# A change to a kernel

A Trainium2 kernel in raw Bass. Each change is traced through the code before it is run; then its result is given, and at the end why.

## The inputs

From the reference program:

~~~python
D_MODEL = 1024
BATCH = 1
SEQ = 512
DEPTH = 2
HEAD_DIM = 64
ATTN_HEADS = 8
ATTN_KV_HEADS = 2
ATTN_GROUP = ATTN_HEADS // ATTN_KV_HEADS
WINDOW = 128
ATTN_BLOCK = 128
ROPE_THETA = 10000.0
RET_HEADS = 4
RET_DK = 64
RET_DV = 64
RET_CHUNK = 128
GLA_HEADS = 4
GLA_DK = 32
GLA_DV = 64
GLA_CHUNK = 64
GLA_GATE_RANK = 16
GLA_GATE_NORMALIZER = 16.0
EPS = 1e-6
ATTN_W = ATTN_HEADS * HEAD_DIM
RET_W = RET_HEADS * RET_DV
GLA_W = GLA_HEADS * GLA_DV
D_MIX = ATTN_W + RET_W + GLA_W
IN_SIZES = (
    ATTN_HEADS * HEAD_DIM, ATTN_KV_HEADS * HEAD_DIM, ATTN_KV_HEADS * HEAD_DIM, ATTN_W,
    RET_HEADS * RET_DK, RET_HEADS * RET_DK, RET_HEADS * RET_DV, RET_W,
    GLA_HEADS * GLA_DK, GLA_HEADS * GLA_DK, GLA_HEADS * GLA_DV, GLA_W,
    GLA_GATE_RANK,
)
D_IN = sum(IN_SIZES)
IN_SPLITS = [int(s) for s in np.cumsum(IN_SIZES)[:-1]]
GRID_W = 64
CTX_LEN = 256
Q_BLOCK = 128
NEG_INF = -1e30
A_Q_HEADS = 8
A_KV_HEADS = 2
A_GROUP = A_Q_HEADS // A_KV_HEADS
B_HEADS = 8
def setup_inputs(seed=0):
    out = dict(first_inputs(seed))
    for name, value in second_inputs(seed + 1).items():
        if name != "x":
            out[name + "_2"] = value
    return out
def setup_inputs(seed=0):
    import zlib
    import numpy as np
    out = dict(_drawn_inputs(seed))
    spreads = {}
    factors = {'b_mod': 2.86,
     'pre_norm_gain': 3.553,
     'post_norm_gain': 6.371,
     'attn_sinks': 8.0,
     'gla_gate_b': 8.0,
     'gla_norm_gain': 8.0,
     'ev_sink_2': 8.0,
     'ev_q_norm_2': 6.237,
     'od_qk_norm_2': 8.0,
     'od_lambda_2': 8.0,
     'od_subln_2': 2.746}
    for name, (base, spread) in spreads.items():
        noise = np.random.default_rng([zlib.crc32(name.encode()), seed]).standard_normal(out[name].shape)
        drawn = base * np.exp(spread * noise) if base else spread * noise
        out[name] = __import__('jax').numpy.asarray(drawn.astype(out[name].dtype))
    for name, factor in factors.items():
        out[name] = (out[name] * factor).astype(out[name].dtype)
    return out
~~~

## The kernel

This version passes the check below. Parts that the changes do not touch are left out, as marked.

~~~python
from contextlib import ExitStack
import math
import numpy as np
import concourse.bass as bass
from concourse import mybir
F32 = mybir.dt.float32
F32R = mybir.dt.float32r
BF16 = mybir.dt.bfloat16
I32 = mybir.dt.int32
U32 = mybir.dt.uint32
ALU = mybir.AluOpType
ACT = mybir.ActivationFunctionType
AX = mybir.AxisListType.X
P = 128
D = 1024
KT = D // P
S = 512
CTX = 256
XT = S // P
CT = CTX // P
TOK = S + CTX
DEPTH = 2
EPS = 1e-6
NEG = -1e30
HALF = 512
# ... lines 26 to 32 left out
EV_IN, OD_IN = 1184, 2304
# ... lines 34 to 36 left out
    at, cols = 0, {}
# ... lines 38 to 57 left out
    src, dst = np.arange(P)[:, None], np.arange(P)[None, :]
# ... lines 59 to 82 left out
    tok = np.arange(S)
# ... lines 84 to 96 left out
    def __init__(self, sem):
        self.sem, self.planned = sem, 0
    def plan(self, n):
        before = self.planned
        self.planned += n
        return before
class Steps:
    def __init__(self, eng, sem):
        self.eng, self.sem, self.n = eng, sem, 0
# ... lines 106 to 109 left out
    def chain(self, ins):
        self.eng.wait_ge(self.sem, self.mark(ins))
def build(nc, a, out):
    with ExitStack() as ctx:
# ... lines 114 to 116 left out
        def at(name, shape, dt, offset):
            assert offset + int(np.prod(shape[1:])) * mybir.dt.size(dt) <= room, (name, offset)
            return nc.alloc_sbuf_tensor_at(name, shape, dt, offset=base + offset)
# ... lines 120 to 125 left out
            def take(name, shape, dt=F32):
                t = at(name, shape, dt, where[0])
                where[0] += (int(np.prod(shape[1:])) * mybir.dt.size(dt) + 31) // 32 * 32
                return t
            take.where = where
            return take
        def signal(name):
            return Signal(ctx.enter_context(nc.semaphore(name)))
        ps = ctx.enter_context(nc.psum_tensor("ps", [P, 8, HALF], F32))
        X = static("x_tokens", [P, XT + CT, D])
        ht_at = place[0]
        HT = static("h_transposed", [P, 2, KT, TOK], F32R)
# ... lines 138 to 154 left out
        minus_half = static("minus_half", [P, 32])
# ... lines 156 to 163 left out
        take = region(arena)
# ... lines 165 to 167 left out
        take = region(arena)
# ... lines 169 to 171 left out
        dve_s = act_s = pool_s = None
        load_in = signal("inputs_landed")
# ... lines 174 to 186 left out
        def sp_waits_phase(sp, n):
            assert not (n and flows(schedule[n - 1]))
            sp.wait_ge(phase_done.sem, 4 * sum(not flows(p) for p in schedule[:n]))
# ... lines 190 to 317 left out
            def __init__(self, jobs, other_loads):
                self.jobs, self.other_loads = jobs, other_loads
# ... lines 320 to 338 left out
        sq_ready, ms_ready, rstd_ready, xn_ready = (signal(n) for n in ("squares_ready", "meansq_ready", "rstd_ready", "xn_ready"))
        ht_turned, ht_high, ht_full, ht_low = (signal(n) for n in ("ht_turned", "ht_high", "ht_full", "ht_low"))
# ... lines 341 to 351 left out
        class NormTransposed:
# ... lines 353 to 386 left out
            def vector(self, dve):
                for g, (kt, r, tiles) in enumerate(self.groups):
                    n = len(tiles) * P
                    dve.wait_ge(ht_turned.sem, self.t0 + g + 1)
                    if g >= 2:
                        dve.wait_ge(ht_low.sem, self.g0 + g - 1)
                    dve.tensor_scalar(h_full[:, g % 2, 0:n], ps[:, g % 8, 0:n], mod_cols[:, self.scale, kt, r:r + 1],
                                      mod_cols[:, self.shift, kt, r:r + 1], ALU.mult, ALU.add).then_inc(ht_full.sem, 1)
            def gpsimd(self, pool):
# ... lines 396 to 399 left out
                for g, (kt, r, tiles) in enumerate(self.groups):
                    n = len(tiles) * P
                    hi = HT[:, 0, kt, tiles[0] * P:tiles[0] * P + n]
                    pool.wait_ge(ht_full.sem, self.f0 + g + 1)
                    pool.wait_ge(ht_high.sem, self.h0 + g + 1)
                    pool.tensor_tensor(HT[:, 1, kt, tiles[0] * P:tiles[0] * P + n], h_full[:, g % 2, 0:n], hi.bitcast(F32),
                                       ALU.subtract).then_inc(ht_low.sem, 1)
            def tensor(self, pe):
                for g, (kt, r, tiles) in enumerate(self.groups):
                    if g >= 8:
                        pe.wait_ge(ht_full.sem, self.f0 + g - 7)
                    for i, t in enumerate(tiles):
                        if kt == 0:
                            pe.wait_ge(xn_ready.sem, self.x0 + t + 1)
                        ins = pe.transpose(ps[:, g % 8, i * P:(i + 1) * P], xn[:, t, kt * P:(kt + 1) * P], ident)
                    ins.then_inc(ht_turned.sem, 1)
            def sync(self, sp):
                if self.sp:
# ... lines 418 to 425 stand in the diff
                assert len(self.groups) % KT == 0
                n = len(self.groups) - len(ready)
                self.t0 = ht_turned.plan(n)
                self.h0, self.g0 = ht_high.plan(len(self.groups)), ht_low.plan(len(self.groups))
                self.bank_signal = ht_low
                self.bank_done = {i % 8: self.g0 + len(ready) + i + 1 for i in range(n)}
            def tensor(self, pe):
                for g, (kt, tiles) in enumerate(self.groups[len(self.ready):]):
                    if g >= 8:
                        pe.wait_ge(ht_low.sem, self.g0 + len(self.ready) + g - 7)
# ... lines 436 to 438 left out
            def views(self, g, kt, tiles):
                hi, lo = (HT[:, s, kt, tiles[0] * P:(tiles[-1] + 1) * P] for s in range(2))
# ... lines 441 to 444 left out
            def scalar(self, act):
                for _ in range(2):
                    weights_high(act, *self.prime)
                for g, (kt, tiles) in enumerate(self.groups):
# ... lines 449 to 460 stand in the diff
            def sync(self, sp):
                pass
        acc_ready, acc_free = signal("acc_ready"), signal("acc_free")
        class Linear:
            def __init__(self, w, chunks, dst, mods=()):
                self.w, self.chunks, self.dst = w, chunks, dst
                self.mods = list(mods) + [[]] * (len(chunks) - len(mods))
                self.a0 = acc_ready.plan(sum(len(t) - 1 for _, _, t in chunks))
                self.f0 = acc_free.plan(sum(len(t) for _, _, t in chunks))
                self.w0 = w_used.plan(4 * len(chunks))
                self.residual = None
                self.source = schedule[-1]
                self.beside = {"dve": {}, "act": {}, "pool": {}}
            def wait_copied(self, eng, c):
                eng.wait_ge(acc_free.sem, self.f0 + sum(len(t) for _, _, t in self.chunks[:c + 1]))
# ... lines 476 to 484 left out
            def scalar(self, act):
# ... lines 486 to 501 left out
                if self.residual:
                    T = self.residual.T
# ... lines 504 to 514 left out
            def tensor(self, pe):
                first = 0
                for (c0, n, tiles), jobs in zip(self.chunks, self.mods):
                    for q in range(4):
                        w = weights_use(pe, 2, n)
                        for i, t in enumerate(tiles, first):
# ... lines 521 to 524 left out
                            for j in range(2):
                                kt = 2 * q + j
# ... lines 527 to 556 left out
        class Residual:
            def __init__(self, gates, last=False):
                self.gates, self.T, self.last = gates, len(gates), last
                self.q0, self.r0, self.x0 = sq_ready.plan(self.T), rstd_ready.plan(self.T), x_added.plan(self.T)
                self.y0 = y_gated.plan(self.T)
                schedule[-1].residual = self
            def square(self, act, t, junk):
                if t:
                    act.wait_ge(sq_ready.sem, self.q0 + t)
                act.activation(junk, Y[:, t, :], ACT.Square, accum_out=sumsq[:, 0, t:t + 1]).then_inc(sq_ready.sem, 1)
# ... lines 567 to 569 left out
            def vector(self, dve):
                for step in range(self.T + 1):
# ... lines 572 to 575 left out
                    if t >= 0:
                        dve.wait_ge(y_gated.sem, self.y0 + t + 1)
                        dve.wait_ge(rstd_ready.sem, self.r0 + t + 1)
                        dve.scalar_tensor_tensor(out=X[:, t, :], in0=Y[:, t, :], scalar=rstd[:, t:t + 1], in1=X[:, t, :],
                                                 op0=ALU.mult, op1=ALU.add).then_inc(x_added.sem, 1)
            def tensor(self, pe):
                pass
            def scalar(self, act):
# ... lines 584 to 594 stand in the diff
                self.blocks = [len(x["values"]) for x in steps]
                self.wide = max(self.blocks) > 4
                self.slots = 3 if self.wide else 6
                self.lag = len(probs) - 1
                self.has_join = [x["kind"] == "joined" for x in steps]
                self.b = {s: s.plan(2 * n) for s in (s_scored, s_max, s_exp)}
                self.b.update({s: s.plan(n) for s in (s_arg, s_sunk, s_inv, s_summed, s_out)})
# ... lines 602 to 607 stand in the diff
                self.rounds = [[(i, min(4, m - i)) for i in range(0, m, 4)] for m in turned]
                self.turn0 = [sum(len(r) for r in self.rounds[:s]) for s in range(n + 1)]
                self.b[s_turned] = s_turned.plan(self.turn0[n])
                self.kept = []
                for s, rounds in enumerate(self.rounds):
# ... lines 613 to 618 left out
                    self.kept.append([(sem, sem.plan(1) + 1) for sem in ((s_kept_a, s_kept_v)[v] for v in by[:len(rounds)])])
# ... lines 620 to 633 left out
            def wait(self, eng, s, count):
                if count > 0:
                    eng.wait_ge(s.sem, self.b[s] + count)
# ... lines 637 to 682 left out
            def sum(self, pe, s):
                x, nb, probs_t = self.steps[s], self.blocks[s], self.probs_t[s % len(self.probs_t)]
# ... lines 685 to 717 left out
            def keep(self, eng, sig, s, r):
# ... lines 719 to 721 left out
                self.wait(eng, s_turned, self.turn0[s] + r + 1)
                self.wait(eng, s_summed, s - len(self.probs_t) + 1)
                src = ps[:, self.turn_bank(r), 0:count * P]
                dst = self.probs_t[s % len(self.probs_t)][:, first * P:(first + count) * P]
                (eng.activation(dst, src, ACT.Copy) if sig is s_kept_a else eng.tensor_copy(dst, src)).then_inc(sig.sem, 1)
            def exponent(self, act, s, i):
                u, w = 2 * s + i, self.width(s)
                r = u % 16
                self.wait(act, s_max, u + 1)
                if i == 0 and s >= len(self.probs):
                    self.wait(act, s_turned, self.turn0[s - len(self.probs) + 1])
                if i == 0 and s >= 8:
                    self.wait(act, s_out, s - 7)
                act.activation(self.probs[s % len(self.probs)][:, i * w:(i + 1) * w], self.scores(u, w), ACT.Exp,
# ... lines 736 to 743 stand in the diff
                        self.wait(act, s_inv, s)
                        act.activation(p, p, ACT.Copy, scale=self.st[:, 5, r:r + 1]).then_inc(s_norm_b.sem, 1)
                    if 0 <= t < n:
# ... lines 747 to 752 left out
                    if s < n:
                        self.exponent(act, s, 1)
                        if self.steps[s]["sink"] is not None:
                            r = 2 * s % 16
                            self.wait(act, s_arg, s + 1)
                            act.activation(self.st[:, 3, r:r + 2], self.st[:, 1, r:r + 2], ACT.Exp).then_inc(s_sunk.sem, 1)
            def maximum(self, dve, s, heads):
                u, w, m = 2 * s + heads[0], self.width(s), len(heads)
                r = u % 16
                self.wait(dve, s_scored, u + m)
# ... lines 763 to 768 left out
                sink = self.steps[s]["sink"]
# ... lines 770 to 774 left out
            def inverse(self, dve, s):
                st, r = self.st, 2 * s % 16
                self.wait(dve, s_exp, 2 * s + 2)
                total = st[:, 2, r:r + 2]
                if self.steps[s]["sink"] is not None:
                    self.wait(dve, s_sunk, s + 1)
                    dve_s.chain(dve.tensor_tensor(st[:, 4, r:r + 2], total, st[:, 3, r:r + 2], ALU.add))
                    total = st[:, 4, r:r + 2]
                dve.reciprocal(st[:, 5, r:r + 2], total).then_inc(s_inv.sem, 1)
            def join(self, dve, s):
                st, r = self.st, 2 * s % 16
                w, probs = self.width(s), self.probs[s % len(self.probs)]
# ... lines 787 to 791 left out
            def finish(self, dve, s):
# ... lines 793 to 796 left out
                    ins = dve.tensor_scalar(x["dst"], sums, self.st[:, 5, r:r + 1], None, ALU.mult)
                elif x["kind"] == "gated":
                    self.wait(dve, s_norm, 2 * s + 2)
                    ins = dve.tensor_tensor(x["dst"], sums, x["other"], ALU.mult)
                else:
                    ins = dve.tensor_copy(x["dst"], sums)
                ins.then_inc(s_out.sem, 1)
            def vector(self, dve):
                n = len(self.steps)
                for loop in range(n + self.lag + 1):
# ... lines 807 to 818 left out
                    if 0 <= t < n:
                        for r in range(len(self.rounds[t])):
                            self.keep(dve, s_kept_v, t, r)
# ... lines 822 to 831 stand in the diff
                        self.wait(pool, s_inv, s + 1)
                        for i in range(1 + self.gated):
# ... lines 834 to 839 stand in the diff
            w = groups * 2 * half
            v = lambda z: z.rearrange("p (h w) -> p h w", w=w)
# ... lines 842 to 855 left out
        class Pieces:
            def __init__(self, groups, pool=None):
# ... lines 858 to 868 left out
            def tensor(self, pe):
                for g, group in enumerate(self.groups):
# ... lines 871 to 874 left out
                    for op in group["ops"]:
                        if op[0] == "turn":
                            _, m, col, src = op
# ... lines 878 to 900 left out
                            ins = eng.tensor_scalar(dst, src, group["scale"], None, ALU.mult)
# ... lines 902 to 913 left out
        class Work:
            def __init__(self, act=None, dve=None, pool=None, sp=None):
                none = lambda eng: None
                self.scalar, self.vector, self.gpsimd, self.sync = act or none, dve or none, pool or none, sp or none
            def tensor(self, pe):
                pass
# ... lines 920 to 945 left out
            def wait(self, eng, s, n):
                if n > 0:
                    eng.wait_ge(s.sem, self.b[s] + n)
# ... lines 949 to 1098 left out
        def heads_view(z, h):
            return z.rearrange("p (h d) -> p h d", h=h)
# ... lines 1101 to 1105 left out
        take = region(arena)
# ... lines 1107 to 1114 left out
        take = region(aux_at)
# ... lines 1116 to 1121 left out
        small = region(small_at)
        pos_i, pos_f = small("positions_int", [P, XT], I32), small("positions", [P, XT])
        sinks = small("sinks", [P, 8])
        neg_sinks = small("neg_sinks", [P, 8])
        stats = small("attention_stats", [P, 7, 16])
# ... lines 1127 to 1129 left out
        headsq = small("head_squares", [P, 64])
        headms = small("head_meansq", [P, 64])
        headr = small("head_rstd", [P, 64])
        half64 = small("minus_half64", [P, 64])
        gla_decay = small("gla_chunk_decay", [P, 8])
# ... lines 1135 to 1141 stand in the diff
        neg_lam = small("neg_lambda", [P, 1])
        lam_exp = small("lambda_exps", [P, 2])
        lambda_summed, lambda_exped = signal("lambda_summed"), signal("lambda_exped")
        assert small.where[0] <= small_at + SMALL, small.where[0] - small_at
        take = region(ht_at)
# ... lines 1147 to 1155 left out
        take = region(ht_at)
        B = take("gla_log_decay_sums", [P, S])
# ... lines 1158 to 1165 left out
        take = region(levels_at)
# ... lines 1167 to 1170 left out
        def tok(t):
            return slice(t * P, (t + 1) * P)
        schedule = []
# ... lines 1174 to 1181 left out
            def sp(eng):
                for dst, src in early:
                    eng.dma_start(dst, src, allow_slow_non_contiguous=True).then_inc(early_landed.sem, 16)
            def act(eng):
                eng.wait_ge(early_landed.sem, 16 * len(early))
                for cond, r, raw in ((0, 0, 0), (0, 1, 0), (1, 0, 1), (1, 1, 2)):
                    eng.activation(c_act[:, cond, :, r], c_raw[:, raw, :], ACT.Silu)
            def dve(eng):
                eng.memset(mod_bias[:, :, :].rearrange("p b n -> p (b n)"), 0.0).then_inc(mod_ready.sem, 1)
                eng.memset(minus_half[:, :], -0.5)
                eng.memset(half64[:, :], -0.5)
                eng.memset(headsq[:, :], 1.0)
                eng.memset(headms[:, :], 1.0)
                eng.wait_ge(early_landed.sem, 16 * len(early))
                eng.tensor_copy(identb[:, :], ident)
# ... lines 1197 to 1247 left out
            def sp(eng):
                if l:
                    sp_waits_phase(eng, barrier)
                for dst, src in small_loads:
                    eng.dma_start(dst, src, allow_slow_non_contiguous=True).then_inc(load_in.sem, 16)
            def dve(eng):
                eng.wait_ge(load_in.sem, loaded)
                eng.tensor_scalar(neg_sinks[:, :], sinks[:, :], -1.0, None, ALU.mult)
                if l == 0:
                    eng.tensor_copy(window[:, :], c1t("window"))
# ... lines 1258 to 1312 left out
            def dve(eng):
                for pair in range(2):
                    v = lambda z: z[:, pair, :].rearrange("p (t n) -> p t n", n=P)
                    eng.tensor_tensor(v(qdT), v(qrT), c1t("rqdecay")[:, pair * P:(pair + 1) * P].unsqueeze(1).to_broadcast([P, XT, P]), ALU.mult)
            def pool(eng):
                eng.memset(ret_s[:, 0], 0.0)
                for t in range(XT):
                    eng.tensor_tensor(heads_view(ret_k[:, t], 4), heads_view(P1[:, t, RK:RV], 4),
                                      c1t("rkdecay").unsqueeze(2).to_broadcast([P, 4, 64]), ALU.mult)
# ... lines 1322 to 1332 left out
            def dve(eng):
                for t in range(XT - 1):
                    for pair in range(2):
                        ins = eng.scalar_tensor_tensor(out=ret_s[:, t + 1, pair], in0=ret_s[:, t, pair], scalar=c1t("rchunk")[:, pair:pair + 1],
                                                       in1=ret_u[:, t, pair], op0=ALU.mult, op1=ALU.add)
                    dve_s.chain(ins)
# ... lines 1339 to 1348 left out
            def dve(eng):
                eng.tensor_scalar(z_min, z_t, gate_b[:, 0:1], 0.0, ALU.add, ALU.min)
            schedule.append(Work(dve=dve))
            def act(eng):
                act_s.chain(eng.activation(z_abs, z_t, ACT.Abs, bias=gate_b[:, 0:1]))
                act_s.chain(eng.activation(z_exp, z_abs, ACT.Exp, scale=-1.0))
                eng.activation(z_t, z_exp, ACT.Ln, bias=1.0)
            def dve(eng):
                for h in range(4):
                    eng.tensor_scalar(g_qh[:, h], gqT[:, :], c1t("gheads")[:, h:h + 1], None, ALU.mult)
# ... lines 1359 to 1366 left out
            def dve(eng):
                b = chunk_view(B[:, :])
                eng.tensor_tensor(chunk_view(dist), b, b[:, :, GLA_C - 1:GLA_C].to_broadcast([P, 8, GLA_C]), ALU.subtract)
            def act(eng):
                eng.activation(fac2, B[:, :], ACT.Exp, scale=1.0 / GATE_NORM)
                eng.activation(gla_decay[:, :], B[:, GLA_C - 1::GLA_C], ACT.Exp, scale=1.0 / GATE_NORM)
# ... lines 1373 to 1386 left out
            def dve(eng):
                for c in range(7):
                    dve_s.chain(eng.scalar_tensor_tensor(out=gla_s[:, c + 1], in0=gla_s[:, c], scalar=gla_decay[:, c:c + 1], in1=gla_u[:, c],
                                                         op0=ALU.mult, op1=ALU.add))
# ... lines 1391 to 1417 left out
            def pool(eng):
                for i in range(2):
                    c = slice(16 * i, 16 * i + 16)
                    eng.wait_ge(ms_ready.sem, m0 + i + 1)
                    eng.tensor_tensor(headr[:, c], headms[:, c], half64[:, c], ALU.pow).then_inc(rstd_ready.sem, 1)
                for t in range(XT):
                    g = heads_view(P1[:, t, GG:GG + 256], 4)
                    ins = eng.tensor_tensor(g, g, gla_gains[:, l, :].unsqueeze(1).to_broadcast([P, 4, 64]), ALU.mult)
                ins.then_inc(rstd_ready.sem, 1)
# ... lines 1427 to 1433 left out
            def __init__(self):
                n = len(LEVELS)
                self.b = {s: s.plan(n) for s in (g_sub, g_ref, g_fac, g_ql, g_kl)}
                self.b[g_mm], self.b[g_cp] = g_mm.plan(n + 1), g_cp.plan(n + 1)
            def wait(self, eng, s, n):
                if n > 0:
                    eng.wait_ge(s.sem, self.b[s] + n)
# ... lines 1441 to 1502 left out
        take = region(arena)
        PE_ = take("proj_even", [P, XT + CT, EV_IN])
        rope_tmp_even = at("rope_tmp_even", [P, 640], F32, take.where[0])
        cqT, ckvT = take("latent_q_t", [P, 2, TOK]), take("latent_kv_t", [P, TOK])
        w_uq, w_ukv = take("w_uq", [P, 2, D * 3 // 4]), take("w_ukv", [P, D])
# ... lines 1508 to 1515 stand in the diff
        probs2_t = [take(f"att_probs_t_two{i}", [P, 2 * TOK]) for i in range(2)]
        assert take.where[0] <= ht_end
        take = region(ht_at)
# ... lines 1519 to 1521 left out
        vb = take("latent_values", [P, XT + CT, HALF])
        kbT, qbT = take("latent_k_t", [96, 4, TOK]), take("latent_q_heads_t", [96, 4, TOK])
        assert take.where[0] <= ht_end, (take.where[0], ht_end)
        take = region(arena)
        PO = take("proj_odd", [P, XT + CT, OD_IN])
        rope_tmp_odd = take("rope_tmp_odd", [P, 640])
        take = region(ht_at)
# ... lines 1529 to 1534 stand in the diff
        def spread(steps, n):
            out, short = [], steps[n:]
# ... lines 1537 to 1547 left out
        def tables(width, t):
            return (c2t(f"cos{width}")[:, t * width:(t + 1) * width], c2t(f"sin{width}")[:, t * width:(t + 1) * width])
        def prelude_even():
# ... lines 1551 to 1558 left out
            def sp(eng):
                sp_waits_phase(eng, barrier)
                for dst, src in small_loads:
                    eng.dma_start(dst, src, allow_slow_non_contiguous=True).then_inc(load_in.sem, 16)
            def dve(eng):
                eng.wait_ge(load_in.sem, loaded)
                eng.tensor_scalar(neg_sinks[:, :], sinks[:, :], -1.0, None, ALU.mult)
                eng.tensor_copy(window[:, :], c2t("window"))
            return sp, dve
        def layer_even():
            g = lambda i: a["norm_g_2"][0, i]
# ... lines 1570 to 1611 stand in the diff
            for kv in range(2):
                groups += both(lambda t: PE_[:, t, 512 + 64 * kv:576 + 64 * kv],
                               [(0, 64, lambda c, kv=kv: kaT[0:64, kv, c]), (0, 64, lambda c, kv=kv: kaT[64:P, kv, c])])
                groups += both(lambda t: PE_[:, t, 768 + P * kv:768 + P * (kv + 1)], [(0, P, lambda c, kv=kv: cqT[:, kv, c])],
                               scale=qn_col[:, kv:kv + 1])
# ... lines 1617 to 1619 left out
            for t in allt:
# ... lines 1621 to 1623 left out
                for j in range(4):
                    kv = j // 2
                    v0 = 640 + 64 * kv
                    steps.append(dict(q=[qaT[half, j, tok(t)] for half in HALVES],
                                      keys=[[(kaT[half, kv, b * P:(b + n) * P], c) for b, n, c in key_runs(blocks)] for half in HALVES],
                                      masks=masks, values=[[PE_[:, b, v0:v0 + 64]] * 2 for b in blocks], sink=2 * j, kind="plain",
# ... lines 1630 to 1635 stand in the diff
            for t in allt:
                groups.append(dict(ops=[("product", (0, P), 0, HALF, [(ckvT[:, tok(t)], w_kv[:, :, 64:128])])], dsts=[(0, P, vb[:, t, :])]))
                groups.append(dict(ops=[("product", (0, P), 0, 256, [(cqT[:, k, tok(t)], w_q[:, k, :, 64:96]) for k in range(2)])],
                                   dsts=[(0, P, qpe[:, t, :])]))
            schedule.append(Pieces(groups))
            tmp_q = at("rope_tmp_latent", [P, 256], F32, ht_at)
            def dve(eng):
                for t in range(XT):
                    x = qpe[:, t, :]
                    dve_s.chain(rotate(eng, dve_s, x, x, *tables(32, t), 8, 2, 8, tmp_q))
# ... lines 1646 to 1657 stand in the diff
                schedule.append(Pieces(groups))
                steps = []
                for t in allt:
# ... lines 1661 to 1681 left out
        def layer_odd():
            g = lambda i: a["norm_g_2"][1, i]
            small_loads = [
# ... lines 1685 to 1691 stand in the diff
                sp_waits_phase(eng, barrier)
                for dst, src in small_loads:
                    eng.dma_start(dst, src, allow_slow_non_contiguous=True).then_inc(load_in.sem, 16)
            schedule.append(NormTransposed(True, 4, 5, (2, HALF), sp))
            allt, xt = range(XT + CT), range(XT)
# ... lines 1697 to 1699 left out
            linear = schedule[-1]
            parts = [(t, 0, 10) if t < XT else (t, 8, 10) for t in allt]
            m0, r0 = ms_ready.plan(1), rstd_ready.plan(4)
            def lambda_sums(eng):
                eng.wait_ge(load_in.sem, loaded)
# ... lines 1705 to 1707 left out
                eng.tensor_reduce(lam_sum[:, :], lam_prod[:, :, :], AX, ALU.add).then_inc(lambda_summed.sem, 1)
# ... lines 1709 to 1715 left out
            def head_squares(eng):
                linear.wait_copied(eng, 1)
# ... lines 1718 to 1763 left out
            for t in xt:
                for j in range(4):
                    kv = j // 2
                    v0, d0 = 640 + 64 * kv, 1792 + j * P
                    steps.append(dict(q=[qcT[half, j, tok(t)] for half in HALVES], keys=keys_of(kcT, kv), masks=[],
                                      values=[[PO[:, b, v0:v0 + 64]] * 2 for b in allt], sink=None, kind="plain", dst=PO[:, t, j * P:(j + 1) * P]))
# ... lines 1770 to 1791 stand in the diff
            schedule.append(FeedForward(a["ffn_w_in_2"][1], a["ffn_w_out_2"][1], XT))
            schedule.append(Residual([2] * XT, last=True))
# ... lines 1794 to 1799 left out
        schedule.append(Work(act=lambda eng: eng.wait_ge(x_landed.sem, 16 * XT)))
# ... lines 1801 to 1806 left out
        def _(sp):
# ... lines 1808 to 1814 left out
        def _(pe):
# ... lines 1816 to 1820 left out
        def _(act):
            nonlocal act_s
            act_s = Steps(act, act_step.sem)
# ... lines 1824 to 1828 left out
        def _(dve):
            nonlocal dve_s
            dve_s = Steps(dve, dve_step.sem)
# ... lines 1832 to 1836 left out
        def _(pool):
            nonlocal pool_s
            pool_s = Steps(pool, pool_step.sem)
# ... lines 1840 to 1847 left out
def lay_out(nc, inputs):
    arrays, args = {}, {}
    tables = {"static": static_constants(), "one": block_one_constants(), "two": block_two_constants()}
# ... lines 1851 to 1864 left out
~~~

## The check

Each version is built for the chip and then run in the instruction-level simulator with its race detector on. The run must end, and the outputs must be finite and agree with the reference within bounds. A version can fail by a data race, a semaphore race, a deadlock, NaN or inf, wrong values, a read of memory that it has not written, or a refusal by the build. The simulator fills memory that was never written with NaN and refuses most reads of bytes that still belong to an earlier tile.

## Change 1, to the kernel above

~~~diff
--- before.py
+++ after.py
@@ -418,8 +418,8 @@
                     self.sp(sp)
         class MixTransposed:
             prime = (2, HALF)
-            def __init__(self, src, tiles, ready):
-                self.src, self.ready, self.T = src, ready, tiles
+            def __init__(self, src, tiles, ready, gain=None):
+                self.src, self.ready, self.T, self.gain = src, ready, tiles, gain
                 kinds = [range(0, XT), range(XT, tiles)][:1 + (tiles > XT)]
                 self.groups = [(kt, range(tiles)) for kt in range(len(ready))]
                 self.groups += [(kt, kind) for kt in range(len(ready), KT) for kind in kinds]
@@ -449,12 +449,17 @@
                     src, hi, lo = self.views(g, kt, tiles)
                     if g >= len(self.ready):
                         act.wait_ge(ht_turned.sem, self.t0 + g - len(self.ready) + 1)
-                    act.activation(hi, src, ACT.Copy).then_inc(ht_high.sem, 1)
+                    scale = 1.0 if g < len(self.ready) or self.gain is None else self.gain
+                    act.activation(hi, src, ACT.Copy, scale=scale).then_inc(ht_high.sem, 1)
             def vector(self, dve):
                 for g, (kt, tiles) in enumerate(self.groups):
                     src, hi, lo = self.views(g, kt, tiles)
                     dve.wait_ge(ht_high.sem, self.h0 + g + 1)
-                    dve.tensor_tensor(lo, src, hi.bitcast(F32), ALU.subtract).then_inc(ht_low.sem, 1)
+                    if g < len(self.ready) or self.gain is None:
+                        ins = dve.tensor_tensor(lo, src, hi.bitcast(F32), ALU.subtract)
+                    else:
+                        ins = dve.scalar_tensor_tensor(out=lo, in0=src, scalar=self.gain, in1=hi.bitcast(F32), op0=ALU.mult, op1=ALU.subtract)
+                    ins.then_inc(ht_low.sem, 1)
             def gpsimd(self, pool):
                 for _ in range(2):
                     weights_low(pool, *self.prime)
@@ -584,11 +589,12 @@
                 pass
             def sync(self, sp):
                 pass
-        s_scored, s_max, s_arg, s_exp, s_sunk, s_inv, s_norm, s_norm_b, s_joined, s_turned, s_kept_a, s_kept_v, s_summed, s_out = (signal("att_" + n) for n in (
-            "scored", "max", "sink_arg", "exp", "sunk", "inverse", "normed", "normed_b", "joined", "turned", "kept_act", "kept_dve", "summed", "out"))
+        s_scored, s_max, s_arg, s_exp, s_sunk, s_inv, s_norm, s_norm_b, s_squared, s_joined, s_turned, s_kept_a, s_kept_v, s_summed, s_out = (signal("att_" + n) for n in (
+            "scored", "max", "sink_arg", "exp", "sunk", "inverse", "normed", "normed_b", "squared", "joined", "turned", "kept_act", "kept_dve", "summed", "out"))
         class Attention:
             TURN_BANK, SUM_BANK = 7, 6
-            def __init__(self, steps, probs, probs_t, stats, neg_sinks=None, sinks=None, neg_lambda=None):
+            def __init__(self, steps, probs, probs_t, stats, neg_sinks=None, sinks=None, neg_lambda=None, squares=None):
+                self.squares = squares
                 self.steps, self.probs, self.probs_t, self.st = steps, probs, probs_t, stats
                 self.neg_sinks, self.sinks, self.neg_lambda = neg_sinks, sinks, neg_lambda
                 n = len(steps)
@@ -602,6 +608,7 @@
                 plain, joined = n - sum(self.has_join), sum(self.has_join)
                 self.gated = steps[0]["kind"] == "gated"
                 self.b[s_norm], self.b[s_joined] = s_norm.plan((1 + self.gated) * plain), s_joined.plan(joined)
+                self.b[s_squared] = s_squared.plan(joined)
                 self.b[s_norm_b] = s_norm_b.plan(0 if self.gated else plain)
                 self.order = [sum(j == k for k in self.has_join[:s]) for s, j in enumerate(self.has_join)]
                 turned = [nb if j else 2 * nb for nb, j in zip(self.blocks, self.has_join)]
@@ -736,8 +743,10 @@
                                bias=self.st[:, 0, r:r + 1], accum_out=self.st[:, 2, r:r + 1]).then_inc(s_exp.sem, 1)
             def scalar(self, act):
                 n = len(self.steps)
-                for loop in range(n + self.lag):
-                    t, s = loop - self.lag, loop
+                for loop in range(n + self.lag + 2):
+                    t, s, v = loop - self.lag, loop, loop - self.lag - 2
+                    if 0 <= v and self.squares is not None and self.has_join[v]:
+                        self.square(act, v)
                     if 1 <= s <= n and not self.gated and not self.has_join[s - 1]:
                         w, r = self.width(s - 1), (2 * s - 1) % 16
                         p = self.probs[(s - 1) % len(self.probs)][:, w:2 * w]
@@ -822,10 +831,8 @@
             def gpsimd(self, pool):
                 n, st = len(self.steps), self.st
                 for loop in range(n + 1):
-                    if loop < n and self.steps[loop]["sink"] is not None:
-                        r, h = 2 * loop % 16, self.steps[loop]["sink"]
-                        self.wait(pool, s_max, 2 * loop + 2)
-                        pool.tensor_tensor(st[:, 1, r:r + 2], st[:, 0, r:r + 2], self.sinks[:, h:h + 2], ALU.add).then_inc(s_arg.sem, 1)
+                    if not self.wide and loop < n:
+                        self.sink_arg(pool, loop)
                     s = loop - 1
                     if s >= 0 and not self.has_join[s]:
                         w, probs = self.width(s), self.probs[s % len(self.probs)]
@@ -834,6 +841,31 @@
                             r = (2 * s + i) % 16
                             p = self.steps[s]["other"][:, 64 * i:64 * i + 64] if self.gated else probs[:, i * w:(i + 1) * w]
                             pool.tensor_scalar(p, p, st[:, 5, r:r + 1], None, ALU.mult).then_inc(s_norm.sem, 1)
+                    if self.wide and loop < n:
+                        self.sink_arg(pool, loop)
+                    v = loop - self.lag - 1
+                    if v >= 0 and self.squares is not None and self.has_join[v]:
+                        self.head_norm(pool, v)
+                for v in range(n - self.lag, n):
+                    if self.squares is not None and self.has_join[v]:
+                        self.head_norm(pool, v)
+            def sink_arg(self, pool, s):
+                if self.steps[s]["sink"] is not None:
+                    st, r, h = self.st, 2 * s % 16, self.steps[s]["sink"]
+                    self.wait(pool, s_max, 2 * s + 2)
+                    pool.tensor_tensor(st[:, 1, r:r + 2], st[:, 0, r:r + 2], self.sinks[:, h:h + 2], ALU.add).then_inc(s_arg.sem, 1)
+            def head_norm(self, pool, s):
+                z, (total, ms, r, _) = self.steps[s]["dst"], self.squares
+                o = self.order[s]
+                c = slice(o, o + 1)
+                self.wait(pool, s_squared, o + 1)
+                pool_s.chain(pool.tensor_scalar(ms[:, c], total[:, c], 1.0 / P, EPS, ALU.mult, ALU.add))
+                pool_s.chain(pool.tensor_tensor(r[:, c], ms[:, c], minus_half[:, 0:1], ALU.pow))
+                pool.tensor_scalar(z, z, r[:, c], None, ALU.mult)
+            def square(self, act, s):
+                o = self.order[s]
+                self.wait(act, s_out, s + 1)
+                act.activation(self.squares[3], self.steps[s]["dst"], ACT.Square, accum_out=self.squares[0][:, o:o + 1]).then_inc(s_squared.sem, 1)
             def sync(self, sp):
                 pass
         def rotate(eng, steps, dst, src, cos, sin, heads, groups, half, tmp):
@@ -1135,7 +1167,7 @@
         qn_col = small("latent_q_gain", [P, 2])
         kvn_col = small("latent_kv_gain", [P, 1])
         qk_gain = small("qk_gain", [P, 2, 64])
-        sub_gain = small("sub_gain", [P, P])
+        sub_gain = small("sub_gain", [P, 1])
         lam_in = small("lambda_in", [P, 4, 64])
         lam_prod = small("lambda_products", [P, 2, 64])
         lam_sum = small("lambda_sums", [P, 2])
@@ -1508,8 +1540,8 @@
         qpe = take("latent_q_rope", [P, XT + CT, 256])
         EV_END = take.where[0]
         take = region(ht_at)
-        rope_p2 = take("rope_tmp_pool_two", [P, 1024])
-        norm_junk = take("latent_squares", [P, XT + CT, 384])
+        rope_p2 = at("rope_tmp_pool_two", [P, 64], F32, EV_END)
+        latent_junk = at("latent_squares", [P, 384], F32, EV_END + 4 * 64)
         take = region(ht_at)
         qaT, kaT = take("even_q_t", [P, 4, TOK]), take("even_k_t", [P, 2, TOK])
         probs2 = [take(f"att_probs_two{i}", [P, 2 * TOK]) for i in range(3)]
@@ -1529,6 +1561,7 @@
         qcT, kcT = take("odd_q_t", [P, 4, S]), take("odd_k_t", [P, 2, TOK])
         qfT, kfT = take("diff_q_t", [P, 4, S]), take("diff_k_t", [P, 4, TOK])
         probs3 = [take(f"att_probs_three{i}", [P, 2 * TOK]) for i in range(2)]
+        diff_junk = take("diff_squares", [P, P])
         probs3.append(at("att_probs_three2", [P, 2 * TOK], F32, arena + (XT + CT) * OD_IN * 4))
         probs3_t = [at(f"att_probs_t_three{i}", [P, 2 * TOK], F32, aux_at + i * 8 * TOK) for i in range(2)]
         assert take.where[0] <= ht_end
@@ -1570,42 +1603,55 @@
             schedule.append(NormTransposed(True, 0, 1, (2, HALF)))
             allt = range(XT + CT)
             jobs = mods_two(0, [(2, "gate", g(1), [0, 1]), (3, "shift", None, [2])], 2)
-            schedule.append(Linear(a["ev_w_in_2"][0], [(0, 512, allt), (512, 416, allt), (928, 256, allt)],
+            schedule.append(Linear(a["ev_w_in_2"][0], [(0, 512, allt), (768, 416, allt), (512, 256, allt)],
                                    lambda t, c0, n: PE_[:, t, c0:c0 + n], [jobs[0:2], jobs[2:4]]))
             linear = schedule[-1]
-            def rotate_qk(eng):
-                linear.wait_copied(eng, 1)
+            def rotate_q(eng):
+                linear.wait_copied(eng, 0)
                 for t in range(XT):
-                    x = PE_[:, t, 0:640]
-                    dve_s.chain(rotate(eng, dve_s, x, x, *tables(64, t), 10, 2, 16, rope_tmp_even))
-            linear.beside["dve"] = {2: [rotate_qk]}
+                    x = PE_[:, t, 0:512]
+                    dve_s.chain(rotate(eng, dve_s, x, x, *tables(64, t), 8, 2, 16, rope_tmp_even))
+            m0, r0 = ms_ready.plan(2), rstd_ready.plan(1)
+            q0 = sq_ready.plan(2)
+            def latent_squares(act):
+                linear.wait_copied(act, 1)
+                for t in allt:
+                    act.activation(latent_junk[:, 0:256], PE_[:, t, 768:1024], ACT.Square, accum_out=headsq[:, t:t + 1])
+                    ins = act.activation(latent_junk[:, 256:384], PE_[:, t, 1024:1152], ACT.Square, accum_out=headsq[:, 8 + t:9 + t])
+                ins.then_inc(sq_ready.sem, 2)
+            def latent_rotate(pool):
+                linear.wait_copied(pool, 1)
+                for t in range(XT):
+                    x = PE_[:, t, 1152:1184]
+                    pool_s.chain(rotate(pool, pool_s, x, x, *tables(32, t), 1, 2, 8, rope_p2))
+            def latent_meansq(eng):
+                eng.wait_ge(sq_ready.sem, q0 + 2)
+                eng.tensor_scalar(headms[:, 0:6], headsq[:, 0:6], 1.0 / 256, EPS, ALU.mult, ALU.add).then_inc(ms_ready.sem, 1)
+                eng.tensor_scalar(headms[:, 8:14], headsq[:, 8:14], 1.0 / 128, EPS, ALU.mult, ALU.add).then_inc(ms_ready.sem, 1)
+            def latent_rstd(pool):
+                pool.wait_ge(ms_ready.sem, m0 + 2)
+                pool.tensor_tensor(headr[:, 0:16], headms[:, 0:16], half64[:, 0:16], ALU.pow).then_inc(rstd_ready.sem, 1)
+            def latent_norm(eng):
+                eng.wait_ge(rstd_ready.sem, r0 + 1)
+                for t in allt:
+                    for c0, c1_, s in ((768, 1024, 0), (1024, 1152, 8)):
+                        z = PE_[:, t, c0:c1_]
+                        eng.tensor_scalar(z, z, headr[:, s + t:s + t + 1], None, ALU.mult)
+            linear.beside["act"] = {2: [latent_squares]}
+            linear.beside["pool"] = {2: [latent_rotate, latent_rstd]}
+            linear.beside["dve"] = {1: [rotate_q], 2: [latent_meansq, latent_norm]}
             barrier2 = len(schedule)
             loaded2 = load_in.plan(32) + 32
             def sp(eng):
                 sp_waits_phase(eng, barrier2)
                 eng.dma_start(w_uq[:, :, :], a["ev_w_uq_2"][0].rearrange("(k p) n -> p k n", p=P)).then_inc(load_in.sem, 16)
                 eng.dma_start(w_ukv[:, :], a["ev_w_ukv_2"][0]).then_inc(load_in.sem, 16)
-            def act(eng):
-                for t in allt:
-                    eng.activation(norm_junk[:, t, 0:256], PE_[:, t, 768:1024], ACT.Square, accum_out=headsq[:, t:t + 1])
-                    eng.activation(norm_junk[:, t, 256:384], PE_[:, t, 1024:1152], ACT.Square, accum_out=headsq[:, 8 + t:9 + t])
-            def pool(eng):
+            def dve(eng):
+                eng.wait_ge(load_in.sem, loaded2 - 32)
                 for t in range(XT):
-                    x = PE_[:, t, 1152:1184]
-                    pool_s.chain(rotate(eng, pool_s, x, x, *tables(32, t), 1, 2, 8, rope_p2))
-            schedule.append(Work(act=act, pool=pool, sp=sp))
-            def dve(eng):
-                eng.tensor_scalar(headms[:, 0:6], headsq[:, 0:6], 1.0 / 256, EPS, ALU.mult, ALU.add)
-                eng.tensor_scalar(headms[:, 8:14], headsq[:, 8:14], 1.0 / 128, EPS, ALU.mult, ALU.add)
-            schedule.append(Work(dve=dve))
-            schedule.append(Work(pool=lambda eng: eng.tensor_tensor(headr[:, 0:16], headms[:, 0:16], half64[:, 0:16], ALU.pow)))
-            def dve(eng):
-                eng.wait_ge(load_in.sem, loaded2)
-                for t in allt:
-                    for c0, c1_, s in ((768, 1024, 0), (1024, 1152, 8)):
-                        z = PE_[:, t, c0:c1_]
-                        eng.tensor_scalar(z, z, headr[:, s + t:s + t + 1], None, ALU.mult)
-            schedule.append(Work(dve=dve))
+                    x = PE_[:, t, 512:640]
+                    dve_s.chain(rotate(eng, dve_s, x, x, *tables(64, t), 2, 2, 16, rope_tmp_even))
+            schedule.append(Work(dve=dve, sp=sp))
             groups = []
             for pair in range(4):
                 groups += both(lambda t: PE_[:, t, pair * P:(pair + 1) * P], [(0, P, lambda c, pair=pair: qaT[:, pair, c])], scale=0.125)
@@ -1630,6 +1676,7 @@
                                       dst=PE_[:, t, j * P:(j + 1) * P]))
             steps = spread(steps, 4 * XT)
             schedule.append(Attention(steps, probs2, probs2_t, stats, neg_sinks, sinks))
+            schedule.append(Work(dve=lambda eng: eng.wait_ge(load_in.sem, loaded2)))
             w_kv = w_ukv[:, :].rearrange("p (h n) -> p h n", h=8)
             w_q = w_uq[:, :, :].rearrange("p k (h n) -> p k h n", h=8)
             groups = []
@@ -1646,12 +1693,13 @@
             schedule.append(Work(dve=dve))
             for four in range(2):
                 groups = []
-                for i in range(4):
+                for i in (0, 2):
                     h = 4 * four + i
+                    two = lambda z, c0, n: [(64 * k, 64 * k + 64, z[0:64, i + k, c0:c0 + n]) for k in range(2)]
                     for c0, n in ((0, S), (S, CTX)):
-                        groups.append(dict(ops=[("product", (0, 64), 0, n, [(w_kv[:, h, 0:64], ckvT[:, c0:c0 + n])])], dsts=[(0, 64, kbT[0:64, i, c0:c0 + n])]))
-                        groups.append(dict(ops=[("product", (0, 64), 0, n, [(w_q[:, k, h, 0:64], cqT[:, k, c0:c0 + n]) for k in range(2)])],
-                                           dsts=[(0, 64, qbT[0:64, i, c0:c0 + n])], scale=96 ** -0.5))
+                        groups.append(dict(ops=[("product", (0, P), 0, n, [(w_kv[:, h:h + 2, 0:64], ckvT[:, c0:c0 + n])])], dsts=two(kbT, c0, n)))
+                        groups.append(dict(ops=[("product", (0, P), 0, n, [(w_q[:, k, h:h + 2, 0:64], cqT[:, k, c0:c0 + n]) for k in range(2)])],
+                                           dsts=two(qbT, c0, n), scale=96 ** -0.5))
                 groups += both(lambda t: PE_[:, t, 1152:1184], [(0, 32, lambda c, i=i: kbT[64:96, i, c]) for i in range(4)])
                 groups += both(lambda t: qpe[:, t, four * P:(four + 1) * P], [(32 * i, 32 * i + 32, lambda c, i=i: qbT[64:96, i, c]) for i in range(4)],
                                scale=96 ** -0.5)
@@ -1685,7 +1733,7 @@
                 (con2[:, :], a["two"]),
                 (qk_gain[:, :, :], a["od_qk_norm_2"][0].partition_broadcast(P)),
                 (lam_in[:, :, :], a["od_lambda_2"][0].partition_broadcast(P)),
-                (sub_gain[:, :], a["od_subln_2"][0].partition_broadcast(P)),
+                (sub_gain[:, :], a["od_subln_2"][0].rearrange("(p o) -> p o", o=1)),
             ]
             barrier, loaded = len(schedule) - 1, load_in.plan(16 * len(small_loads)) + 16 * len(small_loads)
             def sp(eng):
@@ -1770,22 +1818,10 @@
                     steps.append(dict(q=[qfT[half, j, tok(t)] for half in HALVES], keys=keys_of(kfT, j), masks=[],
                                       values=[PO[:, b, d0:d0 + P] for b in allt], sink=None, kind="joined",
                                       dst=PO[:, t, 768 + j * P:768 + (j + 1) * P]))
-            schedule.append(Attention(steps, probs3, probs3_t, stats, neg_lambda=neg_lam[:, 0:1]))
-            dsq = at("diff_squares", [P, XT, HALF], F32, ht_at)
-            def dve(eng):
-                dve_s.chain(eng.tensor_tensor(dsq[:], PO[:, 0:XT, 768:1280], PO[:, 0:XT, 768:1280], ALU.mult))
-                dve_s.chain(eng.tensor_reduce(headsq[:, 0:16], dsq[:].rearrange("p t (h d) -> p (t h) d", d=P), AX, ALU.add))
-                eng.tensor_scalar(headms[:, 0:16], headsq[:, 0:16], 1.0 / P, EPS, ALU.mult, ALU.add)
-            schedule.append(Work(dve=dve))
-            schedule.append(Work(pool=lambda eng: eng.tensor_tensor(headr[:, 0:16], headms[:, 0:16], half64[:, 0:16], ALU.pow)))
-            def dve(eng):
-                for t in xt:
-                    for h in range(4):
-                        z = PO[:, t, 768 + h * P:768 + (h + 1) * P]
-                        eng.scalar_tensor_tensor(out=z, in0=z, scalar=headr[:, 4 * t + h:4 * t + h + 1], in1=sub_gain[:, :], op0=ALU.mult, op1=ALU.mult)
-            schedule.append(Work(dve=dve))
+            schedule.append(Attention(steps, probs3, probs3_t, stats, neg_lambda=neg_lam[:, 0:1],
+                                      squares=(headsq, headms, headr, diff_junk)))
             schedule.append(MixTransposed(lambda t, kt: PO[:, t, (kt * P if kt < 4 else 256 + kt * P):(kt * P if kt < 4 else 256 + kt * P) + P], XT,
-                                          [PO[:, 0:XT, kt * P:(kt + 1) * P] for kt in range(4)]))
+                                          [PO[:, 0:XT, kt * P:(kt + 1) * P] for kt in range(4)], gain=sub_gain[:, 0:1]))
             schedule.append(Linear(a["od_w_out_2"][0], [(n * HALF, HALF, xt) for n in range(2)], lambda t, c0, n: Y[:, t, c0:c0 + n]))
             schedule.append(Residual([0] * XT))
             schedule.append(NormTransposed(False, 6, 7, (4, GROUP)))
~~~

### Trace

1. Hunks in order.
- MixTransposed takes `gain`; hi becomes a scaled Copy and lo a `scalar_tensor_tensor`, for kt >= len(ready).
- Attention gains semaphore `s_squared`, planned once per joined step, and `squares`.
- Its scalar loop runs two trips longer and calls `square`.
- Its Pool loop moves the sink argument after the normalisation when wide, and adds `head_norm`.
- `sub_gain` becomes [P, 1].
- `rope_p2` (64 columns) and `latent_junk` (384 columns) move to EV_END.
- `diff_junk` [P, 128] is added.
- The even Linear's chunks become 0:512, 768:1184, 512:768. Latent squares, rotation and norm run beside it, on sq_ready +2, ms_ready +2 and rstd_ready +1.
- A Work rotates 512:640 while SP loads w_uq and w_ukv; the wait for them moves behind the attention.
- Latent products go in head pairs.
- The `sub_gain` load changes, and three odd Work phases become `squares=`.

2. Gain. Columns kt = 4..7 are the four differential heads of 128. After the transpose, the partition is the index within the head, so `sub_gain[:, 0:1]` holds the right factor. hi = round(g·src) and lo = g·src − hi. DVE has one PSUM tensor (src), one SBUF tensor (hi) and a pointer scalar, which is legal. A Copy with a pointer scale already appears as `scale=self.st[:, 5, r:r + 1]`. The load gives [P, 1] from 128 values. Closed.

3. Space. EV_END − arena = PE_ 28416 + cqT 6144 + ckvT 3072 + w_uq 6144 + w_ukv 4096 + qpe 6144 = 54016. The scratch ends at 54016 + 256 + 1536 = 55808. The odd arena reaches 55296 + 6144 = 61440, so it fits. It no longer lies in HT, which the Linear is reading. Odd HT: 8192 + 6144 + 8192 + 12288 + 12288 = 47104, plus 512 = 47616, against HT's 2·8·768·4 = 49152. Closed.

4. Chunks. Chunk 1 is columns 768..1183. `wait_copied(act, 1)` waits f0 + 6 + 6 = f0 + 12, which covers every latent column read. `rotate_q` waits f0 + 6 for 0:512. The two key heads at 512:640 are rotated after the Linear's phase. Its tmp, 640 columns at cqT, ends before cqT is filled by the later Pieces. The 32-column rotation fits in the 64-column tmp if the tmp is as wide as its input, as with 256 for 8 heads of 32; the body of `rotate` is left out.

5. Beside chain. ACT squares raise sq_ready to q0+2; DVE waits q0+2, then raises ms_ready twice; Pool waits m0+2 and raises rstd_ready; DVE waits r0+1. Can it deadlock? It could if Pool ran its jobs before its chunk-2 weights while DVE ran its own after the chunk-2 copies. The placement of beside jobs is left out, so nothing is claimed. Plans and increments agree: 2, 2, 1.

6. What does ACT write in `latent_squares`? At t=0: `activation(latent_junk[:, 0:256], ...)`, then 256:384. At t=1: 0:256 again, then 256:384 again; at t=5 the same bytes for the sixth time. Only the last instruction has `then_inc(sq_ready.sem, 2)`, and the loop contains no wait or chain. Are these writes ordered? The old code wrote `norm_junk[:, t, 0:256]`, separate bytes per t. `Residual.square`, with one junk, first does `act.wait_ge(sq_ready.sem, self.q0 + t)` on ACT's own previous square; its accumulator columns differ per t and Y is only read, so the only bytes that wait can protect are the junk. The Trainium skill calls ACT's queue strict FIFO, but on VectorE it warns that a drain does not make a same-engine read-after-write safe; it does not say that two in-flight ACT writes to one address are ordered. Here five rewrites of each range have no semaphore between them. This suspicion stays open as a write-write race.

7. The same in Attention. `square(v)` writes diff_junk, and the next square waits only on `s_out`, count s+1. That comes from steps whose exponents were issued before the previous square. The s_inv wait comes after `square` within a trip. Later exponent waits may order it through DVE, but the DVE order is left out. Weaker than step 6.

8. Attention progress. lag = 2. `square(v)` runs in ACT loop v+4 and waits s_out v+1. Pool's `head_norm(v)` runs in its loop v+3. ACT before loop v+4 needs s_max up to step v+3 and turned rounds of step v+1, for which Pool's work lies in loop v+2. No cycle. Last: ACT loops to n+3, so v = n−1; Pool covers n−2 and n−1 in the tail. The o+1 counts run 1..16 over 16 joined steps. `head_norm` chains ms and r before z. The squares read dst before s_squared and Pool overwrites it after. Closed.

9. Wide sink argument. Pool normalises step s−1 after s_inv s, which needs sunk(s−1), and its argument was issued one trip earlier. ACT's sunk(s) comes after its own s_inv wait. No cycle.

10. Weight loads. DVE waits loaded2−32, a count that its prelude already waited for. The wait for loaded2 stands in a Work before the Pieces that read w_kv and w_q. The DMAs start after the Linear's phase and write bytes that attention does not use. Closed.

11. Pairs. `w_q[:, k, h:h + 2, 0:64]` has 2·64 = 128 stationary columns. Output partitions 0:64 go to head i and 64:128 to i+1; i is 0 or 2, and `two` is called at once. Copies across partition starts already exist (32·i to 64). The outputs per head are unchanged. Closed.

12. Weighing. Values, space and semaphore totals come out right. What remains is the reuse of latent_junk by consecutive ACT writes with no wait, met in the even Linear before the weaker diff_junk case. It is present on every schedule if the detector asks for same-engine write ordering, as the guard in `Residual.square` suggests. The forecast is a data race on latent_junk, with real uncertainty over whether the detector counts FIFO writes on ACT.

Verdict before the run: it fails with a data race (chance of passing: 42 in 100).

### Result

The version was refused by the build.

~~~text
AssertionError: matmul: the stationary operand (lhsT) lowers to [[1024, 128], [128, 2], [1, 64]], which must be a [K, M] pattern with exactly one free dimension (got 3 dims including the partition dim); slice or rearrange lhsT so its free dims merge (the compiler back end: "RHS AP can only have one free dimension")
  line 1898, in kernel: build(nc, args, out)
  line 1850, in build: @block.tensor
  line 1853, in _: phase.tensor(pe)
  line 915, in tensor: ins = pe.matmul(ps[p0:p1, b, col:col + n], l, r, start=(i == 0 and first),
~~~

## Trying a fix

The build refuses a matmul whose stationary operand lowers to [[1024, 128], [128, 2], [1, 64]]. That is `w_kv[:, h:h + 2, 0:64]`: rows of 1024, two heads 128 apart, 64 key columns each. Only one free dimension is allowed, and these do not merge. The pair lines of the change set it off; `w_q[:, k, h:h + 2, 0:64]`, heads 96 apart, has the same slip. A repair can put paired columns side by side. Single heads would build too, but drop the pairing. Loading the non-rotary columns first keeps it: `w_ukv` holds 512 key then 512 value columns, each `w_uq` row 512 plain then 256 rotary. The loads become six, 96 counts. Another operand is malformed: `square` hands `activation` the bare tensor `diff_junk`, which needs `[:, :]` to be an access pattern.

~~~diff
--- before.py
+++ after.py
@@ -1642,11 +1642,17 @@
             linear.beside["dve"] = {1: [rotate_q], 2: [latent_meansq, latent_norm]}
             barrier2 = len(schedule)
-            loaded2 = load_in.plan(32) + 32
+            loaded2 = load_in.plan(96) + 96
             def sp(eng):
                 sp_waits_phase(eng, barrier2)
-                eng.dma_start(w_uq[:, :, :], a["ev_w_uq_2"][0].rearrange("(k p) n -> p k n", p=P)).then_inc(load_in.sem, 16)
-                eng.dma_start(w_ukv[:, :], a["ev_w_ukv_2"][0]).then_inc(load_in.sem, 16)
+                heads = lambda z: z.rearrange("p (h n) -> p h n", h=8)
+                for k in range(2):
+                    src = heads(a["ev_w_uq_2"][0].rearrange("(k p) n -> k p n", p=P)[k])
+                    eng.dma_start(heads(w_uq[:, k, 0:512]), src[:, :, 0:64]).then_inc(load_in.sem, 16)
+                    eng.dma_start(heads(w_uq[:, k, 512:768]), src[:, :, 64:96]).then_inc(load_in.sem, 16)
+                src = heads(a["ev_w_ukv_2"][0])
+                eng.dma_start(heads(w_ukv[:, 0:512]), src[:, :, 0:64]).then_inc(load_in.sem, 16)
+                eng.dma_start(heads(w_ukv[:, 512:1024]), src[:, :, 64:128]).then_inc(load_in.sem, 16)
             def dve(eng):
-                eng.wait_ge(load_in.sem, loaded2 - 32)
+                eng.wait_ge(load_in.sem, loaded2 - 96)
                 for t in range(XT):
                     x = PE_[:, t, 512:640]
@@ -1678,10 +1684,8 @@
             schedule.append(Attention(steps, probs2, probs2_t, stats, neg_sinks, sinks))
             schedule.append(Work(dve=lambda eng: eng.wait_ge(load_in.sem, loaded2)))
-            w_kv = w_ukv[:, :].rearrange("p (h n) -> p h n", h=8)
-            w_q = w_uq[:, :, :].rearrange("p k (h n) -> p k h n", h=8)
             groups = []
             for t in allt:
-                groups.append(dict(ops=[("product", (0, P), 0, HALF, [(ckvT[:, tok(t)], w_kv[:, :, 64:128])])], dsts=[(0, P, vb[:, t, :])]))
-                groups.append(dict(ops=[("product", (0, P), 0, 256, [(cqT[:, k, tok(t)], w_q[:, k, :, 64:96]) for k in range(2)])],
+                groups.append(dict(ops=[("product", (0, P), 0, HALF, [(ckvT[:, tok(t)], w_ukv[:, 512:1024])])], dsts=[(0, P, vb[:, t, :])]))
+                groups.append(dict(ops=[("product", (0, P), 0, 256, [(cqT[:, k, tok(t)], w_uq[:, k, 512:768]) for k in range(2)])],
                                    dsts=[(0, P, qpe[:, t, :])]))
             schedule.append(Pieces(groups))
@@ -1698,6 +1702,6 @@
                     two = lambda z, c0, n: [(64 * k, 64 * k + 64, z[0:64, i + k, c0:c0 + n]) for k in range(2)]
                     for c0, n in ((0, S), (S, CTX)):
-                        groups.append(dict(ops=[("product", (0, P), 0, n, [(w_kv[:, h:h + 2, 0:64], ckvT[:, c0:c0 + n])])], dsts=two(kbT, c0, n)))
-                        groups.append(dict(ops=[("product", (0, P), 0, n, [(w_q[:, k, h:h + 2, 0:64], cqT[:, k, c0:c0 + n]) for k in range(2)])],
+                        groups.append(dict(ops=[("product", (0, P), 0, n, [(w_ukv[:, 64 * h:64 * h + P], ckvT[:, c0:c0 + n])])], dsts=two(kbT, c0, n)))
+                        groups.append(dict(ops=[("product", (0, P), 0, n, [(w_uq[:, k, 64 * h:64 * h + P], cqT[:, k, c0:c0 + n]) for k in range(2)])],
                                            dsts=two(qbT, c0, n), scale=96 ** -0.5))
                 groups += both(lambda t: PE_[:, t, 1152:1184], [(0, 32, lambda c, i=i: kbT[64:96, i, c]) for i in range(4)])
@@ -1820,5 +1824,5 @@
                                       dst=PO[:, t, 768 + j * P:768 + (j + 1) * P]))
             schedule.append(Attention(steps, probs3, probs3_t, stats, neg_lambda=neg_lam[:, 0:1],
-                                      squares=(headsq, headms, headr, diff_junk)))
+                                      squares=(headsq, headms, headr, diff_junk[:, :])))
             schedule.append(MixTransposed(lambda t, kt: PO[:, t, (kt * P if kt < 4 else 256 + kt * P):(kt * P if kt < 4 else 256 + kt * P) + P], XT,
                                           [PO[:, 0:XT, kt * P:(kt + 1) * P] for kt in range(4)], gain=sub_gain[:, 0:1]))
~~~

Both stationary operands become one run of 128 columns, and the value and rotary products keep their head order. Space is unchanged, and six loads of 16 match the plan of 96. The junk operand becomes an access pattern. The new risk is the loads in runs of 64 and 32 elements. The refused build never reached the race detector, so the unguarded rewrites of `latent_junk` and step 7's weaker `diff_junk` case are untested; they weigh most. Chance of passing: 48 in 100.

The patched version failed with a data race.

~~~text
RaceCondition: Single-core race (core 0)
WRITE(latent_squares_147) without proper synchronization with prior op WRITE(latent_squares_147) which is Activation instruction #387, but this WRITE is only synchronized with Activation instructions through #385.
Prior Instruction I-15075 : ACT Activation wait:S[acc_free]>=84 out=[dt.float32@latent_squares_147_set:[[384, 128], [1, 256]], dt.float32@head_squares_98_set:[[64, 128], [1, 1]]] in=[dt.float32@proj_even_139_set+768:[[7104, 128], [1, 256]], 0, 1, 0] func=ActivationFunctionType.Square 
Current Instruction I-15077 : ACT Activation out=[dt.float32@latent_squares_147_set:[[384, 128], [1, 256]], dt.float32@head_squares_98_set+1:[[64, 128], [1, 1]]] in=[dt.float32@proj_even_139_set+1952:[[7104, 128], [1, 256]], 0, 1, 0] func=ActivationFunctionType.Square 
~~~

### A second try, on top of the first

The first fault is gone: the build accepts both paired operands, and a fault that the refusal hid now shows. It is step 6's: ACT rewrites `latent_junk` with nothing between. The current write to `latent_squares` is the first square of t = 1 (`head_squares` +1, `proj_even` +1952 = 1184 + 768). The prior one, Activation #387, wrote the same 256 columns for t = 0, and ACT is synchronized only through #385. The change set this off by folding the separate rows of `norm_junk` into one, with a single increment after the last square. A repair can make ACT wait for each pair of squares before the next; waiting on the second covers both, as the `ret_s` loop's chain does for its two writes. `square` reuses `diff_junk` likewise and gets a wait on its own earlier `s_squared`.

~~~diff
--- before.py
+++ after.py
@@ -866,4 +866,6 @@
                 o = self.order[s]
                 self.wait(act, s_out, s + 1)
+                if o:
+                    self.wait(act, s_squared, o)
                 act.activation(self.squares[3], self.steps[s]["dst"], ACT.Square, accum_out=self.squares[0][:, o:o + 1]).then_inc(s_squared.sem, 1)
             def sync(self, sp):
@@ -1619,4 +1621,6 @@
                     act.activation(latent_junk[:, 0:256], PE_[:, t, 768:1024], ACT.Square, accum_out=headsq[:, t:t + 1])
                     ins = act.activation(latent_junk[:, 256:384], PE_[:, t, 1024:1152], ACT.Square, accum_out=headsq[:, 8 + t:9 + t])
+                    if t < XT + CT - 1:
+                        act_s.chain(ins)
                 ins.then_inc(sq_ready.sem, 2)
             def latent_rotate(pool):
~~~

Five chains order the six pairs of latent squares, and the last pair keeps its increment of 2 on `sq_ready`, so no planned total changes. Each later `square` waits for o earlier ones, all issued before it on ACT, so that wait adds no cycle. The rest of the change is still unproven: the beside norm, the moved rotation, the gain and the 16 differential norms. Another hidden race or a deadlock there is the remaining risk; their counts agree. Chance of passing: 70 in 100.

The patched version passed the check.

The run confirms the patched version under the detector; it was not run on a chip. The patch cures the reported race: five waits order six pairs of latent squares. No printed line reads `latent_junk`, and each square has its own accumulator column, so the order of these rewrites changes no value in the printed code; the waits meet the detector's demand. One pair can no longer overlap the next on ACT, while head pairing and the small scratch stay. No printed run tested the wait on `s_squared` alone, or the `[:, :]` added to `diff_junk`, so neither is proven necessary, and the first try's word that this operand is malformed stays unproven. Dropping `w_kv` and `w_q` supposed no use in left-out lines; the build bears that out.

## Why change 1 failed

The rule that decides the refusal, exactly one free dimension for lhsT, comes from the build's message. The old `w_kv[:, h, 0:64]` took one head, hence one run. As the build refuses the version, no program exists.

The second fault has its own rule, from the race report: two ACT writes to the same SBUF bytes need a wait or an explicit drain that orders the second after the first, even though ACT's queue is strict FIFO. `norm_junk[:, t, ...]` kept them apart by address.

The trace in hindsight. Step 11 went wrong. It quoted `w_q[:, k, h:h + 2, 0:64]`, counted "2·64 = 128 stationary columns" and closed on the outputs, assuming that 128 columns in all make a legal lhsT. The removed lines took one head at a time as the stationary operand; `w_kv[:, :, 64:128]` kept two free dimensions as a moving operand. Step 12 then wrongly passed over it.

Step 6 named the unordered rewrites of `latent_junk`, and the run of the first try bears it out. Step 7's weaker case, `diff_junk`, was never reported: that run stopped before it, and the patched version already holds `self.wait(act, s_squared, o)`. Step 7 did not look at the form of that operand: `squares` carries `diff_junk` without a slice, which the patched version writes as `diff_junk[:, :]`. No run shows whether the bare form would have failed.

To carry over. When a change merges several heads into one matmul, write out the stationary operand's [step, count] pairs from the tensor's row and the view, and check that its free dimensions merge into one; a column total of 128 does not show it. When it folds separate scratch rows into one, look for a wait between the rewrites, even on one engine.
